# A change to a kernel

A Trainium2 kernel in raw Bass. Each change is traced through the code before it is run; then its result is given, and at the end why.

## The inputs

From the reference program:

~~~python
D_MODEL = 1024
BATCH = 1
SEQ = 512
DEPTH = 1
CHUNK = 64
QBLK = 128
N_HEADS_A = 4
HEAD_DIM_A = 64
V_DIM_A = 2 * HEAD_DIM_A
ATTN_WIDTH = N_HEADS_A * V_DIM_A
CONV_WIDTH = D_MODEL // 2
CONV_K = 31
N_REL_BUCKETS = 32
REL_MAX_DIST = 128
N_GROUPS = 8
EXPERTS_PER_GROUP = 8
N_EXPERTS = N_GROUPS * EXPERTS_PER_GROUP
TOP_K = 2
D_EXPERT = D_MODEL // 2
MOE_BLK = 128
EPS = 1e-6
Q_COLS = N_HEADS_A * 2 * HEAD_DIM_A
K_COLS = N_HEADS_A * 2 * HEAD_DIM_A
V_COLS = ATTN_WIDTH
GLU_COLS = 2 * CONV_WIDTH
GATE_COLS = 2 * D_MODEL
IN_COLS = Q_COLS + K_COLS + V_COLS + GLU_COLS + GATE_COLS
kernel_name = "hybrid_diffattn_conformer_hmoe_block"
_drawn_inputs = setup_inputs
def setup_inputs(seed: int = 0) -> dict:
    key = jax.random.key(seed)
    ks = jax.random.split(key, 26)
    def nrm(k, shape, scale):
        return jax.random.normal(k, shape, jnp.float32) * scale
    L, D = DEPTH, D_MODEL
    return {
        "x": nrm(ks[0], (BATCH, SEQ, D), 1.0),
        "w_in": nrm(ks[1], (L, D, IN_COLS), D ** -0.5),
        "lambda_q1": nrm(ks[2], (L, HEAD_DIM_A), 0.1),
        "lambda_k1": nrm(ks[3], (L, HEAD_DIM_A), 0.1),
        "lambda_q2": nrm(ks[4], (L, HEAD_DIM_A), 0.1),
        "lambda_k2": nrm(ks[5], (L, HEAD_DIM_A), 0.1),
        "g_subln": 1.0 + nrm(ks[6], (L, V_DIM_A), 0.02),
        "rel_bias": nrm(ks[7], (N_REL_BUCKETS, N_HEADS_A), 0.2),
        "w_attn_up": nrm(ks[8], (L, ATTN_WIDTH, D), ATTN_WIDTH ** -0.5),
        "w_dw": nrm(ks[9], (L, CONV_K, CONV_WIDTH), CONV_K ** -0.5),
        "b_dw": nrm(ks[10], (L, CONV_WIDTH), 0.02),
        "g_conv_ln": 1.0 + nrm(ks[11], (L, CONV_WIDTH), 0.02),
        "b_conv_ln": nrm(ks[12], (L, CONV_WIDTH), 0.02),
        "w_conv_pw2": nrm(ks[13], (L, CONV_WIDTH, D), CONV_WIDTH ** -0.5),
        "b_conv_pw2": nrm(ks[14], (L, D), 0.02),
        "w_out": nrm(ks[15], (L, D, D), D ** -0.5),
        "g_mix": 1.0 + nrm(ks[16], (L, D), 0.02),
        "g_ffn": 1.0 + nrm(ks[17], (L, D), 0.02),
        "w_router_group": nrm(ks[18], (L, D, N_GROUPS), D ** -0.5),
        "b_router_group": nrm(ks[19], (L, N_GROUPS), 0.01),
        "w_router_expert": nrm(ks[20], (L, D, N_EXPERTS), D ** -0.5),
        "b_router_expert": nrm(ks[21], (L, N_EXPERTS), 0.01),
        "w_exp_gate": nrm(ks[22], (L, N_EXPERTS, D, D_EXPERT), D ** -0.5),
        "w_exp_up": nrm(ks[23], (L, N_EXPERTS, D, D_EXPERT), D ** -0.5),
        "w_exp_down": nrm(ks[24], (L, N_EXPERTS, D_EXPERT, D), D_EXPERT ** -0.5),
        "g_final": 1.0 + nrm(ks[25], (D,), 0.02),
    }
def setup_inputs(seed=0):
    import zlib
    import numpy as np
    out = dict(_drawn_inputs(seed))
    spreads = {}
    factors = {'g_subln': 10.534,
     'g_conv_ln': 13.082,
     'b_conv_ln': 13.62,
     'b_conv_pw2': 10.194,
     'b_router_group': 25.118,
     'b_router_expert': 30.363,
     'g_final': 7.924,
     'lambda_k2': 2.728,
     'g_ffn': 5.582}
    for name, (base, spread) in spreads.items():
        noise = np.random.default_rng([zlib.crc32(name.encode()), seed]).standard_normal(out[name].shape)
        drawn = base * np.exp(spread * noise) if base else spread * noise
        out[name] = __import__('jax').numpy.asarray(drawn.astype(out[name].dtype))
    for name, factor in factors.items():
        out[name] = (out[name] * factor).astype(out[name].dtype)
    return out
~~~

## The kernel

This version passes the check below. Parts that the changes do not touch are left out, as marked.

~~~python
import math
from contextlib import ExitStack
import numpy as np
import concourse.bass as bass
from concourse import mybir
F32 = mybir.dt.float32
I32 = mybir.dt.int32
U32 = mybir.dt.uint32
ALU = mybir.AluOpType
ACT = mybir.ActivationFunctionType
X = mybir.AxisListType.X
P = 128
SEQ, D = 512, 1024
T = SEQ // P
KD = D // P
CHUNK = 64
HEADS, HD, VD = 4, 64, 128
CW = 512
KC = CW // P
TAPS = 31
BUCKETS, MAX_DIST = 32, 128
GROUPS, EPG = 8, 8
NE = GROUPS * EPG
DE = 512
BLK = 64
AHEAD = 2
MAXB = 80
MINLOOP = 2 * SEQ // BLK - AHEAD
NW = 512
# ... lines 30 to 32 left out
FAR = 1.0e6
# ... lines 34 to 57 left out
    put("pos", np.tile(np.arange(BLK), (P, 1)))
    put("block", np.tile(np.arange(MAXB + 1), (P, 1)))
# ... lines 60 to 64 left out
    put("ahead_slot", np.tile(BLK * np.arange(AHEAD), (P, 1)))
# ... lines 66 to 102 left out
def block_kernel(nc, a, out):
    def ap(name):
        return a[name]
    y_dram = nc.dram_tensor("expert_rows", [4 * SEQ, D // 2], F32, kind="Internal").ap()
    bias_dram = nc.dram_tensor("bias_rows", [HEADS, 5 * P], F32, kind="Internal").ap()
    with ExitStack() as ctx:
        def sb(name, shape, dt=F32):
            return ctx.enter_context(nc.sbuf_tensor("sb_" + name, shape, dt))
        def ps(name, shape):
            return ctx.enter_context(nc.psum_tensor("ps_" + name, shape, F32))
        def sem(name):
            return ctx.enter_context(nc.semaphore(name))
# ... lines 115 to 133 left out
        def const(name, rows=P):
            at, w = CONST[name]
            return consts[0:rows, at:at + w]
# ... lines 137 to 150 left out
        onehot = scratch[:, 512:768].rearrange("p (t s) -> p t s", t=T)
# ... lines 152 to 156 left out
        y_sb = scratch[:, 2816:3840].rearrange("p (b s) -> p b s", b=2)
# ... lines 158 to 162 left out
        def temp(*shape, rows=P):
            n = math.prod(shape)
            place = next(s for s in spare if s[1] + n <= 2048)
            view = place[0][0:rows, place[1]:place[1] + n]
            place[1] += n
            if len(shape) == 2:
                view = view.rearrange("p (a b) -> p a b", b=shape[1])
            if len(shape) == 3:
                view = view.rearrange("p (a b c) -> p a b c", b=shape[1], c=shape[2])
            if len(shape) == 4:
                view = view.rearrange("p (a b c d) -> p a b c d", b=shape[1], c=shape[2], d=shape[3])
            return view
        at_row, ge = temp(2 * T, P), temp(2 * T, MAXB + 1)
        in_block, at_pos = temp(2 * T, MAXB), temp(2 * T, BLK)
        hot_e, hot_sum = temp(2, T, NE), temp(T, NE)
        logits, sel, rank = temp(T, GROUPS + NE), temp(T, GROUPS, EPG), temp(T, NE)
        g_e, hot_g, hot_1, hot_2, le = (temp(T, EPG) for _ in range(5))
        gbest, code, m1, m2, d_e, gden, eden = (temp(T) for _ in range(7))
# ... lines 181 to 186 stand in the diff
        ps_t = ps("aT", [P, 512])
        ps_o = ps("o", [P, 512])
        ps_oT = ps("oT", [P, P])
        ps_gu, ps_rows, ps_hTb = bank
        ps_actT = ps_t
        ps_y, ps_slots = ps_s[:, 0, :], ps_s[:, 1, :]
# ... lines 193 to 199 left out
        link_v = sem("link_v")
# ... lines 201 to 213 left out
        xc_ready, sq_ready = sem("xc_ready"), sem("sq_ready")
        ln_ready, u_ready = sem("ln_ready"), sem("u_ready")
        gate_ready, merged = sem("gate_ready"), sem("merged")
        x2_sq, x2_rms = sem("x2_sq"), sem("x2_rms")
# ... lines 218 to 224 stand in the diff
        place_free = sem("place_free")
        gu_used, down_used = sem("gu_used"), sem("down_used")
        hot_b, rows_done, rows_ready = sem("hot_b"), sem("rows_done"), sem("rows_ready")
# ... lines 228 to 235 stand in the diff
        col = [0]
        def cols(n):
            col[0] += n
            assert col[0] <= 512
# ... lines 240 to 246 left out
        wts = cols(2 * T)
        dest = cols(2 * T)
        small_i = sb("small_i", [P, MAXB], I32)
        count_i = sb("count_i", [1, 1], I32)
        slots = sb("slots", [P, MAXB])
        idx = sb("idx", [P, 2], U32)
        tick = sb("tick", [1, 3])
        onorm = sb("onorm", [P, 2, P])
        sq2 = sb("sq2", [P, 2, SEQ])
        ln = sb("ln", [P, SEQ])
# ... lines 257 to 262 left out
        }
        for j in range(4):
            at = OG + 2 * CW + j * NW
# ... lines 266 to 271 stand in the diff
            return bass.ds(6 * (b & 1) + i, n)
        def chunk(name):
            i = CHUNKS.index(name) % NRING
# ... lines 275 to 289 left out
        block = ctx.enter_context(nc.Block())
        @block.sync
        def _(sp):
            for t in range(T):
                sp.dma_start(x[:, t, :], ap("x")[0, t * P:(t + 1) * P, :]).then_inc(in_x[t], 16)
            sp.wait_ge(in_const, 16)
            sp.wait_ge(in_small, 16 * (len(VEC_ROWS) + 2))
            for n, name in enumerate(CHUNKS):
                if n >= NRING:
                    tile_ready(sp, *LAST_TILE[CHUNKS[n - NRING]])
                if name in ("up", "pw2"):
                    src = ap("w_attn_up" if name == "up" else "w_conv_pw2")[0].rearrange("(c p) n -> p c n", p=P)
                    sp.dma_start(chunk(name), src).then_inc(in_ring[n % NRING], 16)
                else:
                    sp.dma_start(chunk(name), chunk_src[name]).then_inc(in_ring[n % NRING], 16)
                if name == "q":
                    sp.dma_start(g_ffn[:, :], ap("g_ffn")[0].partition_broadcast(P)).then_inc(in_router, 16)
                    sp.dma_start(b_r[:, 0:GROUPS], ap("b_router_group")[0].partition_broadcast(P)).then_inc(in_router, 16)
                    sp.dma_start(b_r[:, GROUPS:], ap("b_router_expert")[0].partition_broadcast(P)).then_inc(in_router, 16)
# ... lines 309 to 315 left out
            def load_sixth(b, i, e):
# ... lines 317 to 323 left out
                sp.dma_start(dst, src).then_inc(in_w[i], 16)
            zero, one = slice(0, 1), slice(1, 2)
            sp.wait_ge(scores_done, STEPS)
            load_sixth(0, 4, zero)
            load_sixth(0, 5, zero)
            sp.wait_ge(merged, KD)
            load_sixth(0, 2, zero)
            load_sixth(0, 3, zero)
            tile_ready(sp, *LAST_TILE["up"])
            for i in (2, 3):
                sp.wait_ge(in_w[i], 16)
                load_sixth(1, i, one)
            tile_ready(sp, "out", 2 * T - 1)
            load_sixth(0, 0, zero)
            load_sixth(0, 1, zero)
# ... lines 339 to 345 stand in the diff
                e = sp.value_load(small_i[0:1, bass.ds(i, 1)], min_val=0, max_val=NE - 1)
                for sixth in range(6):
                    if sixth in (0, 2):
                        sp.wait_ge(gu_used, 2 * i + 1 + sixth // 2)
                    if sixth == 4:
                        sp.wait_ge(down_used, i + 1)
                    sp.wait_ge(in_w[sixth], 16 * i + 32)
# ... lines 353 to 359 stand in the diff
                    .then_inc(in_y[t], 16)
            for t in range(T):
                sp.wait_ge(fin_ready, t + 1)
                sp.dma_start(out[0, t * P:(t + 1) * P, :], x[:, t, :]).then_inc(out_done, 16)
            sp.wait_ge(out_done, 16 * T)
        @block.gpsimd
# ... lines 366 to 372 stand in the diff
            pool.wait_ge(bias_out, 16)
            for h in range(HEADS):
# ... lines 375 to 396 stand in the diff
            def link(ins):
                n_link[0] += 1
                ins.then_inc(link_s, 1)
                act_e.wait_ge(link_s, n_link[0])
# ... lines 401 to 416 left out
            act_e.activation(scratch[0:HEADS, 0:512], ps_s[0:HEADS, 0, :], ACT.Copy).then_inc(rb_ready, 1)
            act_e.activation(scratch[0:HEADS, 512:640], ps_s[0:HEADS, 1, 0:P], ACT.Copy).then_inc(rb_ready, 1)
# ... lines 419 to 433 left out
            for m in range(HEADS):
                tile_ready(act_e, "k", m)
                act_e.activation(kT[:, m, :], bank_of("k", m)[:, :], ACT.Copy).then_inc(copied("k", m), 1)
            for t in range(T):
                tile_ready(act_e, "v", t)
                act_e.activation(v_sb[:, t, :], bank_of("v", t)[:, :], ACT.Copy).then_inc(copied("v", t), 1)
# ... lines 440 to 446 left out
            def copy_aT(s):
# ... lines 448 to 451 left out
                act_e.activation(aT[:, s % 2, 0:n], ps_t[:, 0:n], ACT.Copy).then_inc(aT_ready, 1)
# ... lines 453 to 461 left out
            for s in range(STEPS + 2):
                if 1 <= s <= STEPS:
                    copy_aT(s - 1)
                if s < STEPS:
                    exps(s)
                    tile_ready(act_e, "gate", s)
                    act_e.activation(gates[:, s, :], bank_of("gate", s)[:, :], ACT.Copy).then_inc(copied("gate", s), 1)
# ... lines 469 to 497 left out
            for t in range(T):
                tile_ready(act_e, "hT", 2 * t + 1)
                act_e.activation(h2T(t)[:, 4:8, :], bank_of("hT", 2 * t + 1)[:, :].rearrange("p (c s) -> p c s", s=P),
                                 ACT.Copy).then_inc(copied("hT", 2 * t + 1), 1)
            act_e.wait_ge(g_exp_in, 1)
# ... lines 503 to 509 stand in the diff
                act_e.wait_ge(actT_done, b + 1)
# ... lines 511 to 521 stand in the diff
            for t in range(T):
                act_e.wait_ge(z_ready, t + 1)
                act_e.activation(h2[:, t, :], x[:, t, :], ACT.Square, scale=D ** -0.5,
                                 accum_out=ssq3[:, t:t + 1]).then_inc(z_sq, 1)
                act_e.wait_ge(z_sq, t + 1)
                act_e.activation(rms3[:, t:t + 1], ssq3[:, t:t + 1], ACT.Sqrt, bias=eps_col).then_inc(z_rms, 1)
        @block.vector
        def _(dve):
            n_link = [0]
            def link(ins):
                n_link[0] += 1
                ins.then_inc(link_v, 1)
                dve.wait_ge(link_v, n_link[0])
            dve.memset(small[:, 511:512], EPS).then_inc(eps_set, 1)
            def square_x(t):
                dve.wait_ge(in_x[t], 16)
                dve.tensor_tensor_reduce(out=xn[:, t, :], in0=x[:, t, :], in1=x[:, t, :], scale=1.0 / D, scalar=0.0,
                                         op0=ALU.mult, op1=ALU.add, accum_out=ssq[:, t:t + 1]).then_inc(x_sq, 1)
            def scale_x(t):
                dve.wait_ge(x_rms, t + 1)
                link(dve.reciprocal(rstd[:, t:t + 1], rms[:, t:t + 1]))
                dve.tensor_scalar(xn[:, t, :], x[:, t, :], rstd[:, t:t + 1], None, ALU.mult).then_inc(xn_ready, 1)
# ... lines 544 to 554 left out
            for c in range(1, KD, 2):
                tile_ready(dve, "xT", c)
                dve.tensor_scalar(hT[:, c, :], bank_of("xT", c)[:, :], vec[:, VEC["g_mix"] + c:VEC["g_mix"] + c + 1],
                                  None, ALU.mult).then_inc(copied("xT", c), 1)
# ... lines 559 to 627 left out
            for s in range(STEPS + 2):
# ... lines 629 to 638 left out
                if s == 10:
                    tile_out(dve, "var", 0)
                    link(dve.reciprocal(ln[:, :], ln[:, :]))
                    for c in range(KC):
                        dve.wait_ge(sq_ready, c + 1)
                        dve.tensor_tensor(conv[:, c, :], conv[:, c, :], ln[:, :], ALU.mult).then_inc(ln_ready, 1)
# ... lines 645 to 648 left out
            for m in range(KD):
                dve.wait_ge(gate_ready, 2 * m + 2)
                tile_ready(dve, "yc", m)
                dve.scalar_tensor_tensor(out=gates[:, m + KD, :], in0=bank_of("yc", m)[:, :],
                                         scalar=vec[:, VEC["b_pw2"] + m:VEC["b_pw2"] + m + 1],
                                         in1=gates[:, m + KD, :], op0=ALU.add, op1=ALU.mult).then_inc(copied("yc", m), 1)
# ... lines 655 to 659 left out
                dve.tensor_tensor(gates[:, m, :], gates[:, m, :], gates[:, m + KD, :], ALU.add).then_inc(merged, 1)
            for t in range(T):
                for half in range(2):
                    tile_ready(dve, "out", 2 * t + half)
                    xs = x[:, t, half * NW:(half + 1) * NW]
                    dve.tensor_tensor(xs, xs, bank_of("out", 2 * t + half)[:, :], ALU.add)\
                        .then_inc(copied("out", 2 * t + half), 1)
            dve.wait_ge(in_router, 16 * 5)
            for t in range(T):
                dve.wait_ge(x2_rms, t + 1)
                link(dve.reciprocal(rstd2[:, t:t + 1], rms2[:, t:t + 1]))
                dve.scalar_tensor_tensor(out=h2[:, t, :].rearrange("p (c q) -> p q c", c=KD),
                                         in0=x[:, t, :].rearrange("p (q c) -> p q c", c=KD), scalar=rstd2[:, t:t + 1],
                                         in1=g_ffn[:, :].rearrange("p (q c) -> p q c", c=KD),
                                         op0=ALU.mult, op1=ALU.mult).then_inc(h2_ready, 1)
# ... lines 675 to 678 left out
            NR = GROUPS + NE
            dve.wait_ge(logits_done, 1)
            lg = ps_s[:, 0, 0:T * NR].rearrange("p (t n) -> p t n", n=NR)
            link(dve.tensor_tensor(logits, lg, b_r[:, :].unsqueeze(1).to_broadcast([P, T, NR]), ALU.add))
            def over(v, n):
                return v.unsqueeze(2).to_broadcast([P, v.shape[1], n])
            def first_max(values, best, code, hot):
                link(dve.tensor_reduce(best, values, X, ALU.max))
                link(dve.tensor_tensor(hot, values, over(best, EPG), ALU.is_equal))
                link(dve.scalar_tensor_tensor(out=hot, in0=hot, scalar=-float(EPG), in1=lane8, op0=ALU.mult, op1=ALU.add))
                link(dve.tensor_reduce(code, hot, X, ALU.min))
                link(dve.tensor_tensor(hot, hot, over(code, EPG), ALU.is_equal))
            lane8 = const("lane8").unsqueeze(1).to_broadcast([P, T, EPG])
            first_max(logits[:, :, 0:GROUPS], gbest, code, hot_g)
            dve.tensor_tensor(g_e, logits[:, :, 0:GROUPS], over(gbest, EPG), ALU.subtract).then_inc(g_exp_in, 1)
            group_hot = hot_g.unsqueeze(3).to_broadcast([P, T, GROUPS, EPG])
            link(dve.tensor_tensor(sel, logits[:, :, GROUPS:].rearrange("p t (g j) -> p t g j", g=GROUPS), group_hot,
                                   ALU.mult))
            link(dve.tensor_reduce(le, sel.rearrange("p t g j -> p t j g"), X, ALU.add))
            first_max(le, m1, code, hot_1)
            link(dve.scalar_tensor_tensor(out=le, in0=hot_1, scalar=NEG, in1=le, op0=ALU.mult, op1=ALU.add))
            first_max(le, m2, code, hot_2)
            dve.tensor_tensor(d_e, m2, m1, ALU.subtract).then_inc(e_exp_in, 1)
            for k, hot in enumerate((hot_1, hot_2)):
# ... lines 703 to 767 stand in the diff
            dve.tensor_copy(hTb, ps_hTb[:, :].rearrange("p (c s) -> p c s", s=P)).then_inc(hTb_ready, 1)
# ... lines 769 to 784 stand in the diff
            yb = dense[:, 0:T * 2048].rearrange("p (t k d) -> p t k d", t=T, k=2)
            for t in range(T):
                dve.wait_ge(in_y[t], 16)
                for k in range(2):
                    ins = dve.scalar_tensor_tensor(out=x[:, t, :], in0=yb[:, t, k, :], scalar=wts[:, 2 * t + k:2 * t + k + 1],
                                                   in1=x[:, t, :], op0=ALU.mult, op1=ALU.add)
# ... lines 791 to 795 left out
            for t in range(T):
                dve.wait_ge(z_rms, t + 1)
                link(dve.reciprocal(rstd3[:, t:t + 1], rms3[:, t:t + 1]))
                dve.scalar_tensor_tensor(out=x[:, t, :], in0=x[:, t, :], scalar=rstd3[:, t:t + 1], in1=g_fin[:, :],
                                         op0=ALU.mult, op1=ALU.mult).then_inc(fin_ready, 1)
        @block.tensor
        def _(pe):
            mm = pe.matmul
# ... lines 804 to 808 left out
            def columns(kind, m, name, j, src):
# ... lines 810 to 812 left out
                for c in range(k):
                    last = mm(dst[:, :], w[:, c, j * P:(j + 1) * P], src[:, c, :], start=c == 0, stop=c == k - 1)
                last.then_inc(tile_done, 1)
# ... lines 816 to 819 left out
            for c in range(KC):
                last = pe.transpose(dst[:, P + 32 * c:P + 32 * c + TAPS], taps_row[:, c * P:(c + 1) * P],
                                    ident[0:TAPS, 0:TAPS])
            last.then_inc(tile_done, 1)
# ... lines 824 to 828 left out
            for c in range(KD):
                dst = open_tile("xT", c)
                for t in range(T):
                    last = pe.transpose(dst[:, t * P:(t + 1) * P], xn[:, t, c * P:(c + 1) * P], ident)
                last.then_inc(tile_done, 1)
            for c in range(KD):
                tile_out(pe, "xT", c)
            for kind, name in (("glu_b", "glu_b"), ("glu_a", "glu_a"), ("q", "q"), ("k", "k")):
# ... lines 837 to 839 left out
                if kind == "glu_b":
                    pe.wait_ge(in_strip, 16 * HEADS)
                    for h in range(HEADS):
                        dst = open_tile("strip", h)
                        mm(dst[:, :], const("flip"), strip[:, h, :], start=True, stop=True).then_inc(tile_done, 1)
            chunk_ready(pe, "v")
            for t in range(T):
                dst = open_tile("v", t)
                for c in range(KD):
                    last = mm(dst[:, :], hT[:, c, t * P:(t + 1) * P], chunk("v")[:, c, :], start=c == 0, stop=c == KD - 1)
                last.then_inc(tile_done, 1)
            def scores(s):
# ... lines 852 to 859 left out
                for m in range(2):
                    last = mm(ps_s[:, m, 0:n], qT[m * HD:(m + 1) * HD, h, i * P:(i + 1) * P],
                              kT[m * HD:(m + 1) * HD, h, 0:n], start=True, stop=True)
                last.then_inc(scores_done, 1)
            def transpose_a(s):
# ... lines 865 to 867 left out
                for j in range(s % T + 1):
                    last = pe.transpose(ps_t[:, j * P:(j + 1) * P], a_sb[:, s % 2, j * P:(j + 1) * P], ident)
                last.then_inc(aT_done, 1)
            def products(s):
# ... lines 872 to 875 left out
                for j in range(i + 1):
                    tile_out(pe, "v", j)
                    last = mm(ps_o[:, 0:P], aT[:, s % 2, j * P:(j + 1) * P],
# ... lines 879 to 885 left out
            for s in range(STEPS + 2):
# ... lines 887 to 893 left out
                if s == 5:
                    pe.wait_ge(conv_step, KC * TAPS)
                    dst = open_tile("mean", 0)
                    for c in range(KC):
                        last = mm(dst[:, :], const("ones"), conv[:, c, :], start=c == 0, stop=c == KC - 1)
                    last.then_inc(tile_done, 1)
                if s == 8:
                    dst = open_tile("var", 0)
                    for c in range(KC):
                        pe.wait_ge(sq_ready, c + 1)
                        last = mm(dst[:, :], const("ones"), sq2[:, c % 2, :], start=c == 0, stop=c == KC - 1)
                        if c < KC - 1:
                            last.then_inc(var_step, 1)
                    last.then_inc(tile_done, 1)
# ... lines 908 to 921 left out
            for t in range(T):
                for half in range(2):
                    dst = open_tile("out", 2 * t + half)
                    w = chunk(f"o{half}")
                    for c in range(KD):
                        last = mm(dst[:, :], gates[:, c, t * P:(t + 1) * P], w[:, c, :], start=c == 0, stop=c == KD - 1)
                    last.then_inc(tile_done, 1)
            pe.wait_ge(in_router, 16 * 5)
            NR = GROUPS + NE
            def router(t):
                tile_out(pe, "hT", 2 * t)
                tile_out(pe, "hT", 2 * t + 1)
                for c in range(KD):
                    last = mm(ps_s[:, 0, t * NR:(t + 1) * NR], h2T(t)[:, c, :], w_r[:, c, :], start=c == 0, stop=c == KD - 1)
                if t == T - 1:
                    last.then_inc(logits_done, 1)
            for t in range(T):
                pe.wait_ge(h2_ready, t + 1)
                for half in range(2):
                    dst = open_tile("hT", 2 * t + half)
                    for c in range(4):
                        last = pe.transpose(dst[:, c * P:(c + 1) * P], h2[:, t, (4 * half + c) * P:(4 * half + c + 1) * P], ident)
                    last.then_inc(tile_done, 1)
                if t:
                    router(t - 1)
            router(T - 1)
# ... lines 948 to 959 stand in the diff
            mm(ps_t[0:NE, 128:129], ident[0:NE, 0:NE], eblk, start=False, stop=True)
# ... lines 961 to 970 stand in the diff
                        last = mm(ps_rows[g * BLK:(g + 1) * BLK, :], onehot[:, t, :], h2[:, t, g * NW:(g + 1) * NW],
                                  start=t == 0, stop=t == T - 1)
                if tiles[-1] == T - 1:
                    last.then_inc(rows_done, 1)
            def transpose_rows():
# ... lines 976 to 982 stand in the diff
            transpose_rows()
            def block_products(b, parity):
                pe.wait_ge(hTb_ready, b + 1)
                for half in range(2):
                    pe.wait_ge(in_w[2 * half], 16 * b + 16)
                    pe.wait_ge(in_w[2 * half + 1], 16 * b + 16)
                    for c in range(4):
                        for g in range(2):
                            last = mm(ps_gu[g * BLK:(g + 1) * BLK, :].rearrange("p (a n) -> p a n", a=2),
                                      hTb[:, c, half * BLK:(half + 1) * BLK],
                                      weights[:, place(parity, 2 * half, 2), c, g * 256:(g + 1) * 256],
                                      start=half + c == 0, stop=half * c == 3)
                    last.then_inc(gu_used, 1)
                pe.wait_ge(hot_b, b + 2)
                gather(range(T - 1))
                pe.wait_ge(act_ready, b + 1)
                for c in range(2):
                    last = pe.transpose(ps_actT[:, c * P:(c + 1) * P], act[:, c * P:(c + 1) * P], ident)
                last.then_inc(actT_done, 1)
                gather([T - 1])
                pe.wait_ge(actT_ready, b + 1)
                for half in range(2):
                    pe.wait_ge(in_w[4 + half], 16 * b + 16)
                    for j in range(2):
                        for g in range(2):
                            last = mm(ps_y[g * BLK:(g + 1) * BLK, :], actT[:, j, half * BLK:(half + 1) * BLK],
                                      weights[:, place(parity, 4 + half), 2 * j + g, :],
                                      start=half + j == 0, stop=half * j == 1)
                    if half == 0:
                        pe.wait_ge(rows_ready, b + 2)
                        transpose_rows()
# ... lines 1014 to 1019 stand in the diff
                    block_products(2 * i + parity + AHEAD, parity)
            with pe.If((nblk & 1) > 0):
                block_products(nblk + (AHEAD - 1), 0)
_INS = ["x", "w_in", "lambda_q1", "lambda_k1", "lambda_q2", "lambda_k2", "g_subln", "rel_bias", "w_attn_up", "w_dw",
        "b_dw", "g_conv_ln", "b_conv_ln", "w_conv_pw2", "b_conv_pw2", "w_out", "g_mix", "g_ffn", "w_router_group",
        "b_router_group", "w_router_expert", "b_router_expert", "w_exp_gate", "w_exp_up", "w_exp_down", "g_final"]
def kernel(**inputs):
# ... lines 1027 to 1036 left out
    out = nc.dram_tensor("out_0", (1, SEQ, D), F32, kind="ExternalOutput").ap()
# ... lines 1038 to 1040 left out
~~~

## The check

Each version is built for the chip and then run in the instruction-level simulator with its race detector on. The run must end, and the outputs must be finite and agree with the reference within bounds. A version can fail by a data race, a semaphore race, a deadlock, NaN or inf, wrong values, a read of memory that it has not written, or a refusal by the build. The simulator fills memory that was never written with NaN and refuses most reads of bytes that still belong to an earlier tile.

## Change 1, to the kernel above

~~~diff
--- before.py
+++ after.py
@@ -181,6 +181,7 @@
         eblk_b, table_m = temp(P, rows=NE), temp(MAXB, rows=NE)
         ecount, eblk, eend, ecmp = temp(1, rows=NE), temp(1, rows=NE), temp(1, rows=NE), temp(SEQ // BLK, rows=NE)
         over_64, extra = temp(T, AHEAD), temp(AHEAD)
+        slot_of = temp(2 * T)
         first_slot, dest64, dblk, dpos = temp(NE), temp(2 * T), temp(2 * T), temp(2 * T)
         bank = [ps(f"proj{i}", [P, 512]) for i in range(NBANK)]
         ps_s = ps("scores", [P, 2, 512])
@@ -218,7 +219,7 @@
         h2_ready = sem("h2_ready")
         logits_done, g_exp_in, g_exp = sem("logits_done"), sem("g_exp_in"), sem("g_exp")
         e_exp_in, e_exp = sem("e_exp_in"), sem("e_exp")
-        hot_ready, count_done = sem("hot_ready"), sem("count_done")
+        hot_ready, count_done, rank_done = sem("hot_ready"), sem("count_done"), sem("rank_done")
         nblk_ready, start_done = sem("nblk_ready"), sem("start_done")
         table_in, table_done, slots_in, slots_done = sem("table_in"), sem("table_done"), sem("slots_in"), sem("slots_done")
         in_w = [sem(f"in_w{i}") for i in range(6)]
@@ -228,8 +229,9 @@
         hTb_done, hTb_ready = sem("hTb_done"), sem("hTb_ready")
         gsig_ready, act_ready = sem("gsig_ready"), sem("act_ready")
         actT_done, actT_ready = sem("actT_done"), sem("actT_ready")
-        y_free, y_ready, idx_ready, y_out = sem("y_free"), sem("y_ready"), sem("idx_ready"), sem("y_out")
-        routed = sem("routed")
+        y_free, y_ready, idx_ready = sem("y_free"), sem("y_ready"), sem("idx_ready")
+        y_out = [sem(f"y_out{i}") for i in range(2)]
+        listed = sem("listed")
         loop_v = sem("loop_v")
         in_gfin, in_y = sem("in_gfin"), [sem(f"in_y{t}") for t in range(T)]
         z_ready, z_sq, z_rms, fin_ready, out_done = sem("z_ready"), sem("z_sq"), sem("z_rms"), sem("fin_ready"), sem("out_done")
@@ -266,6 +268,8 @@
             chunk_src[f"g{j}"] = w_in[:, :, at:at + NW]
         w_out = ap("w_out")[0].rearrange("(c p) n -> p c n", p=P)
         chunk_src["o0"], chunk_src["o1"] = w_out[:, :, 0:NW], w_out[:, :, NW:D]
+        def of_parity(b):
+            return slice(b % 2, b % 2 + 1) if isinstance(b, int) else bass.ds(b & 1, 1)
         def place(b, i, n=1):
             if isinstance(b, int):
                 return slice(6 * (b % 2) + i, 6 * (b % 2) + i + n)
@@ -339,7 +343,7 @@
             for i in (4, 5, 0, 1):
                 sp.wait_ge(in_w[i], 16)
                 load_sixth(1, i, one)
-            sp.wait_ge(routed, 1)
+            sp.wait_ge(listed, 1)
             sp.dma_start(g_fin[:, :], ap("g_final").partition_broadcast(P)).then_inc(in_gfin, 16)
             nblk = sp.value_load(count_i[0:1, 0:1], min_val=MINLOOP, max_val=MAXB - AHEAD)
             with sp.Fori(0, nblk) as i:
@@ -353,7 +357,8 @@
                     if sixth == 0:
                         sp.sem_inc(place_free, 1)
                     load_sixth(i + AHEAD, sixth, bass.ds(e, 1))
-            sp.wait_ge(y_out, 16 * nblk + 16 * AHEAD)
+            sp.wait_ge(y_out[0], 16 * ((nblk + AHEAD + 1) // 2))
+            sp.wait_ge(y_out[1], 16 * ((nblk + AHEAD) // 2))
             for t in range(T):
                 dst = dense[:, t * 2048:(t + 1) * 2048]
                 sp.dma_start(dst, y_dram[4 * t * P:4 * (t + 1) * P, :].rearrange("(p r) n -> p (r n)", r=4))\
@@ -366,7 +371,6 @@
         def _(pool):
             pool.memset(pad[:, :, 0:TAPS - 1], 0.0).then_inc(pad_zero, 1)
             pool.memset(tick[:, 0:2], 0.0).then_inc(tick_set, 1)
-            pool.memset(tick[:, 2:3], 0.0).then_inc(y_free, 1)
             pool.wait_ge(tick_set, 1)
             pool.wait_ge(rb_ready, 2)
             pool.dma_start(bias_dram, scratch[0:HEADS, 0:5 * P]).then_inc(bias_out, 16)
@@ -375,22 +379,31 @@
                 row = bias_dram[h, 0:SEQ]
                 pool.dma_start(strip[:, h, :], bass.AP(tensor=row.tensor, offset=row.offset, ap=[[1, P], [1, SEQ]]))\
                     .then_inc(in_strip, 16)
-            pool.wait_ge(routed, 1)
-            def scatter(b):
+            def scatter(b, parity):
                 pool.wait_ge(y_ready, b + 1)
                 pool.wait_ge(tick_set, b + 1)
                 pool.tensor_tensor(tick[:, 1:2], tick[:, 0:1], tick[:, 0:1], ALU.mult).then_inc(tick_set, 1)
                 pool.indirect_dma_start(
-                    out=y_dram, out_offset=bass.IndirectOffsetOnAxis(ap=idx[:, 0:1], axis=0),
-                    in_=y_sb[:, 0, :], in_offset=None, bounds_check=4 * SEQ - 1, oob_is_err=False).then_inc(y_out, 16)
-                pool.wait_ge(y_out, 16 * b + 16)
-                pool.wait_ge(y_free, b + 1)
+                    out=y_dram, out_offset=bass.IndirectOffsetOnAxis(ap=idx[:, parity:parity + 1], axis=0),
+                    in_=y_sb[:, parity, :], in_offset=None, bounds_check=4 * SEQ - 1,
+                    oob_is_err=False).then_inc(y_out[parity], 16)
+            def release(b, parity, count):
+                pool.wait_ge(y_out[parity], 16 * count)
+                if not (isinstance(b, int) and b == 0):
+                    pool.wait_ge(y_free, b)
                 pool.tensor_tensor(tick[:, 2:3], tick[:, 0:1], tick[:, 0:1], ALU.mult).then_inc(y_free, 1)
-            for b in range(AHEAD):
-                scatter(b)
+            scatter(0, 0)
+            scatter(1, 1)
+            release(0, 0, 1)
+            pool.wait_ge(listed, 1)
             nblk = pool.value_load(count_i[0:1, 0:1], min_val=MINLOOP, max_val=MAXB - AHEAD)
-            with pool.Fori(0, nblk) as i:
-                scatter(i + AHEAD)
+            with pool.Fori(0, nblk // 2) as i:
+                scatter(2 * i + 2, 0)
+                release(2 * i + 1, 1, i + 1)
+                scatter(2 * i + 3, 1)
+                release(2 * i + 2, 0, i + 2)
+            with pool.If((nblk & 1) > 0):
+                scatter(nblk + (AHEAD - 1), 0)
         @block.scalar
         def _(act_e):
             n_link = [0]
@@ -503,7 +516,6 @@
             act_e.activation(g_e, g_e, ACT.Exp).then_inc(g_exp, 1)
             act_e.wait_ge(e_exp_in, 1)
             act_e.activation(d_e, d_e, ACT.Exp).then_inc(e_exp, 1)
-            act_e.wait_ge(routed, 1)
             def block_scalar(b):
                 act_e.wait_ge(gu_used, 2 * b + 2)
                 act_e.activation(gsig, ps_gu[:, 0:256], ACT.Silu).then_inc(gsig_ready, 1)
@@ -511,11 +523,14 @@
                 act_e.activation(actT, ps_actT[:, 0:256].rearrange("p (c s) -> p c s", s=P), ACT.Copy)\
                     .then_inc(actT_ready, 1)
                 act_e.wait_ge(down_used, b + 1)
-                act_e.wait_ge(y_free, b + 1)
+                if not isinstance(b, int):
+                    act_e.wait_ge(y_free, b - 1)
                 act_e.wait_ge(idx_ready, b + 1)
-                act_e.activation(y_sb[:, 0, :], ps_y, ACT.Copy).then_inc(y_ready, 1)
+                act_e.activation(y_sb[:, of_parity(b), :].rearrange("p a s -> p (a s)"), ps_y, ACT.Copy)\
+                    .then_inc(y_ready, 1)
             for b in range(AHEAD):
                 block_scalar(b)
+            act_e.wait_ge(listed, 1)
             nblk = act_e.value_load(count_i[0:1, 0:1], min_val=MINLOOP, max_val=MAXB - AHEAD)
             with act_e.Fori(0, nblk) as i:
                 block_scalar(i + AHEAD)
@@ -703,65 +718,71 @@
                 link(dve.tensor_tensor(hot_e[:, k].rearrange("p t (g j) -> p t g j", g=GROUPS), group_hot,
                                        hot.unsqueeze(2).to_broadcast([P, T, GROUPS, EPG]), ALU.mult))
             dve.tensor_tensor(hot_sum, hot_e[:, 0], hot_e[:, 1], ALU.add).then_inc(hot_ready, 1)
-            dve.wait_ge(g_exp, 1)
-            link(dve.tensor_reduce(gden, g_e, X, ALU.add))
-            dve.wait_ge(e_exp, 1)
-            link(dve.tensor_scalar(eden, d_e, 1.0, None, ALU.add))
-            link(dve.tensor_tensor(eden, eden, gden, ALU.mult))
-            w_tk = wts.rearrange("p (t k) -> p t k", k=2)
-            link(dve.reciprocal(w_tk[:, :, 0], eden))
-            link(dve.tensor_tensor(w_tk[:, :, 1], w_tk[:, :, 0], d_e, ALU.mult))
+            pos8 = const("pos").unsqueeze(1).to_broadcast([P, 2 * T, BLK])
+            pos4 = const("pos").unsqueeze(1).to_broadcast([P, T, BLK])
+            ranks = ps_o[:, 0:T * NE].rearrange("p (t e) -> p t e", t=T)
             dve.wait_ge(count_done, 1)
             link(dve.tensor_copy(ecount, ps_t[0:NE, 0:1]))
             link(dve.tensor_scalar(ecmp, const("block", NE)[:, 0:SEQ // BLK], float(BLK), ecount, ALU.mult, ALU.is_lt))
             link(dve.tensor_reduce(eblk, ecmp, X, ALU.add))
             link(dve.tensor_scalar(eblk, eblk, const("ahead", NE), 0.0, ALU.subtract, ALU.max))
             dve.tensor_scalar(eblk_b, const("ones", NE), eblk, None, ALU.mult).then_inc(nblk_ready, 1)
+            dve.wait_ge(rank_done, 1)
+            link(dve.tensor_tensor(onehot, over(ranks[:, :, 0], BLK), pos4, ALU.is_equal))
+            dve.tensor_tensor(onehot, onehot, over(hot_sum[:, :, 0], BLK), ALU.mult).then_inc(hot_b, 1)
             dve.wait_ge(start_done, 1)
+            link(dve.tensor_scalar(eend, ps_t[0:NE, 128:129], 0.0, None, ALU.add))
+            dve.tensor_scalar(table_m, const("block", NE)[:, 0:MAXB], eend, None, ALU.is_ge).then_inc(table_in, 1)
+            link(dve.tensor_copy(count_i[0:1, 0:1], ps_t[0:1, 192:193]))
             link(dve.tensor_scalar(first_slot, ps_t[:, 64:64 + NE], float(BLK), float(AHEAD * BLK), ALU.mult, ALU.add))
-            link(dve.tensor_scalar(eend, ps_t[0:NE, 128:129], 0.0, None, ALU.add))
-            link(dve.tensor_copy(count_i[0:1, 0:1], ps_t[0:1, 192:193]))
-            dve.tensor_scalar(table_m, const("block", NE)[:, 0:MAXB], eend, None, ALU.is_ge).then_inc(table_in, 1)
-            link(dve.tensor_tensor(extra, first_slot[:, 0:AHEAD], const("ahead_slot"), ALU.subtract))
-            link(dve.tensor_scalar(extra, extra, -float(BLK), None, ALU.add))
-            link(dve.tensor_copy(first_slot[:, 0:AHEAD], const("ahead_slot")))
-            ranks = ps_o[:, 0:T * NE].rearrange("p (t e) -> p t e", t=T)
-            link(dve.tensor_scalar(over_64, ranks[:, :, 0:AHEAD], float(BLK), None, ALU.is_ge))
-            link(dve.tensor_tensor(over_64, over_64, extra.unsqueeze(1).to_broadcast([P, T, AHEAD]), ALU.mult))
-            link(dve.tensor_tensor(rank, ps_o[:, 0:T * NE].rearrange("p (t e) -> p t e", t=T),
-                                   first_slot.unsqueeze(1).to_broadcast([P, T, NE]), ALU.add))
-            link(dve.tensor_tensor(rank[:, :, 0:AHEAD], rank[:, :, 0:AHEAD], over_64, ALU.add))
-            d_tk = dest.rearrange("p (t k) -> p t k", k=2)
-            for k in range(2):
-                link(dve.tensor_tensor(hot_sum, hot_e[:, k], rank, ALU.mult))
-                link(dve.tensor_reduce(d_tk[:, :, k], hot_sum, X, ALU.add))
-            blocks64 = const("block").unsqueeze(1).to_broadcast([P, 2 * T, MAXB + 1])
-            link(dve.tensor_scalar(dest64, dest, 1.0 / BLK, None, ALU.mult))
-            link(dve.tensor_tensor(ge, over(dest64, MAXB + 1), blocks64, ALU.is_ge))
-            link(dve.tensor_reduce(dblk, ge, X, ALU.add))
-            link(dve.scalar_tensor_tensor(out=dpos, in0=dblk, scalar=-float(BLK), in1=dest, op0=ALU.mult, op1=ALU.add))
-            link(dve.tensor_scalar(dpos, dpos, float(BLK), None, ALU.add))
-            link(dve.tensor_tensor(in_block, ge[:, :, 0:MAXB], ge[:, :, 1:MAXB + 1], ALU.subtract))
-            pos8 = const("pos").unsqueeze(1).to_broadcast([P, 2 * T, BLK])
-            link(dve.tensor_tensor(at_pos, over(dpos, BLK), pos8, ALU.is_equal))
-            link(dve.tensor_tensor(at_row[:, :, 0:BLK], at_pos, over(const("row"), BLK), ALU.mult))
-            dve.tensor_copy(at_row[:, :, BLK:P], at_row[:, :, 0:BLK]).then_inc(slots_in, 1)
-            dve.wait_ge(slots_done, 1)
-            link(dve.tensor_scalar(slots[:, :], ps_slots[:, 0:MAXB], 0.0, FAR, ALU.is_equal, ALU.mult))
-            link(dve.scalar_tensor_tensor(out=slots[:, :], in0=ps_slots[:, 0:MAXB], scalar=const("half"), in1=slots[:, :],
-                                          op0=ALU.add, op1=ALU.add))
             dve.wait_ge(table_done, 1)
             link(dve.tensor_scalar(small_i[0:1, :], ps_t[0:1, 256:256 + MAXB], float(NE - 1), None, ALU.min))
+            dve.engine_nop().then_inc(listed, 1)
+            link(dve.scalar_tensor_tensor(out=extra, in0=first_slot[:, 0:AHEAD], scalar=-float(BLK),
+                                          in1=const("ahead_slot"), op0=ALU.add, op1=ALU.subtract))
+            link(dve.tensor_copy(first_slot[:, 0:AHEAD], const("ahead_slot")))
+            link(dve.scalar_tensor_tensor(out=over_64, in0=ranks[:, :, 0:AHEAD], scalar=float(BLK),
+                                          in1=extra.unsqueeze(1).to_broadcast([P, T, AHEAD]),
+                                          op0=ALU.is_ge, op1=ALU.mult))
+            link(dve.tensor_tensor(rank, ranks, first_slot.unsqueeze(1).to_broadcast([P, T, NE]), ALU.add))
+            link(dve.tensor_tensor(rank[:, :, 0:AHEAD], rank[:, :, 0:AHEAD], over_64, ALU.add))
+            for k in range(2):
+                link(dve.tensor_tensor(hot_e[:, k], hot_e[:, k], rank, ALU.mult))
+                link(dve.tensor_reduce(slot_of.rearrange("p (t k) -> p t k", k=2)[:, :, k], hot_e[:, k], X, ALU.add))
+            dve.tensor_scalar(dest, slot_of, -float(BLK), None, ALU.add).then_inc(loop_v, 2)
+            def prepare_slots():
+                blocks64 = const("block").unsqueeze(1).to_broadcast([P, 2 * T, MAXB + 1])
+                link(dve.tensor_scalar(dest64, slot_of, 1.0 / BLK, None, ALU.mult))
+                link(dve.tensor_tensor(ge, over(dest64, MAXB + 1), blocks64, ALU.is_ge))
+                link(dve.tensor_reduce(dblk, ge, X, ALU.add))
+                link(dve.scalar_tensor_tensor(out=dpos, in0=dblk, scalar=-float(BLK), in1=slot_of,
+                                              op0=ALU.mult, op1=ALU.add))
+                link(dve.tensor_scalar(dpos, dpos, float(BLK), None, ALU.add))
+                link(dve.tensor_tensor(in_block, ge[:, :, 0:MAXB], ge[:, :, 1:MAXB + 1], ALU.subtract))
+                link(dve.tensor_tensor(at_pos, over(dpos, BLK), pos8, ALU.is_equal))
+                link(dve.tensor_tensor(at_row[:, :, 0:BLK], at_pos, over(const("row"), BLK), ALU.mult))
+                dve.tensor_copy(at_row[:, :, BLK:P], at_row[:, :, 0:BLK]).then_inc(slots_in, 1)
+            def take_slots():
+                dve.wait_ge(slots_done, 1)
+                link(dve.tensor_scalar(slots[:, :], ps_slots[:, 0:MAXB], 0.0, FAR, ALU.is_equal, ALU.mult))
+                link(dve.scalar_tensor_tensor(out=slots[:, :], in0=ps_slots[:, 0:MAXB], scalar=const("half"),
+                                              in1=slots[:, :], op0=ALU.add, op1=ALU.add))
+            def weigh_choices():
+                dve.wait_ge(g_exp, 1)
+                link(dve.tensor_reduce(gden, g_e, X, ALU.add))
+                dve.wait_ge(e_exp, 1)
+                link(dve.tensor_scalar(eden, d_e, 1.0, None, ALU.add))
+                link(dve.tensor_tensor(eden, eden, gden, ALU.mult))
+                w_tk = wts.rearrange("p (t k) -> p t k", k=2)
+                link(dve.reciprocal(w_tk[:, :, 0], eden))
+                link(dve.tensor_tensor(w_tk[:, :, 1], w_tk[:, :, 0], d_e, ALU.mult))
             hot_k = onehot2.rearrange("p t k s -> p (t k) s")
             def next_onehot(before, after):
-                if before is not None:
-                    dve.wait_ge(loop_v, before)
+                dve.wait_ge(loop_v, before)
                 dve.tensor_tensor(hot_k, over(dest, BLK), pos8, ALU.is_equal).then_inc(loop_v, 1)
                 dve.wait_ge(loop_v, after)
                 dve.tensor_scalar(dest, dest, -float(BLK), None, ALU.add).then_inc(loop_v, 1)
                 dve.tensor_tensor(onehot, onehot2[:, :, 0, :], onehot2[:, :, 1, :], ALU.add).then_inc(hot_b, 1)
-            dve.engine_nop().then_inc(routed, 1)
-            next_onehot(None, 1)
             dve.wait_ge(rows_done, 1)
             dve.tensor_copy(rows_sb, ps_rows[:, :]).then_inc(rows_ready, 1)
             dve.wait_ge(hTb_done, 1)
@@ -769,16 +790,22 @@
             def block_vector(b, block_slots):
                 dve.wait_ge(rows_done, b + 1)
                 next_onehot(2 * b + 2, 2 * b + 3)
+                if isinstance(b, int) and b == 0:
+                    prepare_slots()
                 dve.wait_ge(gsig_ready, b + 1)
                 dve.tensor_tensor(act, gsig, ps_gu[:, 256:512], ALU.mult).then_inc(act_ready, 1)
                 dve.wait_ge(rows_done, b + 2)
                 dve.tensor_copy(rows_sb, ps_rows[:, :]).then_inc(rows_ready, 1)
                 dve.wait_ge(hTb_done, b + 2)
                 dve.tensor_copy(hTb, ps_hTb[:, :].rearrange("p (c s) -> p c s", s=P)).then_inc(hTb_ready, 1)
-                dve.wait_ge(y_free, b + 1)
-                dve.tensor_copy(idx[:, 0:1], block_slots).then_inc(idx_ready, 1)
+                if isinstance(b, int) and b == 0:
+                    take_slots()
+                if not isinstance(b, int):
+                    dve.wait_ge(y_free, b - 1)
+                dve.tensor_copy(idx[:, of_parity(b)], block_slots).then_inc(idx_ready, 1)
             for b in range(AHEAD):
                 block_vector(b, slots[:, b:b + 1])
+            weigh_choices()
             nblk = dve.value_load(count_i[0:1, 0:1], min_val=MINLOOP, max_val=MAXB - AHEAD)
             with dve.Fori(0, nblk) as i:
                 block_vector(i + AHEAD, slots[:, AHEAD:][:, bass.ds(i, 1)])
@@ -948,12 +975,13 @@
             ones, before = const("ones"), const("before")
             pe.wait_ge(hot_ready, 1)
             for t in range(T):
-                mm(ps_t[0:NE, 0:1], hot_sum[:, t, :], ones[:, 0:1], start=t == 0, stop=t == T - 1)
-            for t in range(T):
-                for u in range(t + 1):
-                    last = mm(ps_o[:, t * NE:(t + 1) * NE], ones if u < t else before, hot_sum[:, u, :],
-                              start=u == 0, stop=u == t)
+                last = mm(ps_t[0:NE, 0:1], hot_sum[:, t, :], ones[:, 0:1], start=t == 0, stop=t == T - 1)
             last.then_inc(count_done, 1)
+            mm(ps_o[:, 0:T * NE], before, hot_sum.rearrange("p t e -> p (t e)"), start=True, stop=False)
+            for u in range(T - 1):
+                last = mm(ps_o[:, (u + 1) * NE:T * NE].rearrange("p (t e) -> p t e", e=NE), ones,
+                          hot_sum[:, u:u + 1, :].to_broadcast([P, T - 1 - u, NE]), start=False, stop=u == T - 2)
+            last.then_inc(rank_done, 1)
             pe.wait_ge(nblk_ready, 1)
             mm(ps_t[:, 64:64 + NE], eblk_b, before[0:NE, 0:NE], start=True, stop=True)
             mm(ps_t[0:NE, 128:129], before[0:NE, 0:NE], eblk, start=True, stop=False)
@@ -961,10 +989,11 @@
             mm(ps_t[0:1, 192:193], eblk, ones[0:NE, 0:1], start=True, stop=True).then_inc(start_done, 1)
             pe.wait_ge(table_in, 1)
             mm(ps_t[0:1, 256:256 + MAXB], ones[0:NE, 0:1], table_m, start=True, stop=True).then_inc(table_done, 1)
-            pe.wait_ge(slots_in, 1)
-            for j in range(2 * T):
-                last = mm(ps_slots[:, 0:MAXB], at_row[:, j, :], in_block[:, j, :], start=j == 0, stop=j == 2 * T - 1)
-            last.then_inc(slots_done, 1)
+            def slot_rows():
+                pe.wait_ge(slots_in, 1)
+                for j in range(2 * T):
+                    last = mm(ps_slots[:, 0:MAXB], at_row[:, j, :], in_block[:, j, :], start=j == 0, stop=j == 2 * T - 1)
+                last.then_inc(slots_done, 1)
             def gather(tiles=range(T)):
                 for t in tiles:
                     for g in range(2):
@@ -976,7 +1005,6 @@
                 for c in range(4):
                     last = pe.transpose(ps_hTb[:, c * P:(c + 1) * P], rows_sb[:, c * P:(c + 1) * P], ident)
                 last.then_inc(hTb_done, 1)
-            pe.wait_ge(routed, 1)
             pe.wait_ge(hot_b, 1)
             gather()
             pe.wait_ge(rows_ready, 1)
@@ -1014,6 +1042,9 @@
                 last.then_inc(down_used, 1)
             for b in range(AHEAD):
                 block_products(b, b)
+                if b == 0:
+                    slot_rows()
+            pe.wait_ge(listed, 1)
             nblk = pe.value_load(count_i[0:1, 0:1], min_val=MINLOOP, max_val=MAXB - AHEAD)
             with pe.Fori(0, nblk // 2) as i:
                 for parity in range(2):
~~~

### Trace

1. Hunks in order.
- New temp `slot_of` [P, 8].
- New semaphores `rank_done`, `y_out[0..1]`, `listed`; `routed` is gone.
- `of_parity(b)` selects slot `b % 2`.
- SP waits on `listed`, then on both `y_out`.
- Pool drops the first `y_free` increment, splits `scatter` and `release`, and loops in pairs.
- ACT writes `y_sb[:, parity]` and waits `y_free >= b-1` only in the loop.
- DVE builds block 0's `onehot` from `ranks`, reorders routing, defers `prepare_slots`, `take_slots`, `weigh_choices`, and writes `idx[:, parity]`.
- PE computes ranks in four matmuls and moves `slot_rows` after block 0.

2. Are the ranks right? The first matmul writes `ps_o[:, 0:256]` with `start=True`, all 128 partitions. Then u = 0, 1, 2 add column totals of tile u into columns 64:256, 128:256, 192:256. The Trainium skill (PSUM — Partial Sum Buffer) states that the first matmul clears the bank's bits and sets those of the columns it writes, so the later ones add. Tile t receives its own prefix plus tiles 0..t-1, as before. The moving operand has a zero step in a free dim; the Trainium skill does not say whether the build accepts that, so this stays a build risk.

3. Is block 0's one-hot right? Old: `dest == pos`, where expert 0 has slot = rank for rank < 64. New: `(ranks[:, :, 0] == pos4) * hot_sum[:, :, 0]`, shape [P, 4, 64], matching `onehot` (256 columns). `hot_sum` is no longer overwritten. This relies on `ahead_slot[0] = 0`, which `BLK * np.arange(AHEAD)` gives. DVE reads `ps_o` after `rank_done`. PE meanwhile writes only `ps_t` and `ps_rows`.

4. PSUM `ps_t`. DVE reads `ecount` after `count_done`; PE's next `ps_t` write waits `nblk_ready`. After `start_done`, DVE reads columns 128:129 under `link`, then issues `table_m` with `table_in`. It then reads `ps_t[0:1, 192:193]` and `ps_t[:, 64:128]`. PE, released by `table_in`, writes `ps_t[0:1, 256:336]`. The old order had `first_slot`, `eend` and `count_i` all linked before `table_in`. The new order puts two reads after it:
`dve.tensor_scalar(table_m, ...).then_inc(table_in, 1)`
`link(dve.tensor_copy(count_i[0:1, 0:1], ps_t[0:1, 192:193]))`
`link(dve.tensor_scalar(first_slot, ps_t[:, 64:64 + NE], ...))`
against `pe.wait_ge(table_in, 1)` and `mm(ps_t[0:1, 256:256 + MAXB], ...)`. `ps_t` is [P, 512] fp32, 2048 bytes, one bank. The write touches partition 0, quadrant 0; both reads touch quadrant 0. `dve.wait_ge(table_done, 1)` stands after both reads, so it orders nothing for them. PE has no wait between `table_in` and the matmul. PE's matmul starts at the completion of `table_m`; DVE issues its first read right behind `table_m`, with no wait on PE. The Trainium skill (PSUM — Partial Sum Buffer) states that a TensorE write and a VectorE read on one bank and quadrant collide even at disjoint columns. This is an unordered bank conflict on every schedule.

5. `loop_v`. `dest` increments by 2, matching the two increments of the removed `next_onehot(None, 1)`. Block 0 waits 2 and 3 and leaves 4; block 1 waits 4 and 5. No wait on 1 remains. `dest = slot_of - 64` equals the old value after one step. `prepare_slots` reads `slot_of`, written under `link`, so the stepping of `dest` does not disturb it.

6. Does the deferred slot path deadlock? DVE block 0: `rows_done >= 1`, `hot_b` to 2, `slots_in`, then `act_ready`, `rows_ready` 2, `hTb_done >= 2`, `take_slots`. PE block 0 needs `hot_b` 2, `act_ready` 1, `actT_ready` 1, `rows_ready` 2, then runs `slot_rows`, whose `slots_in` is long set. `idx_ready` 1 follows, ACT copies y. No cycle. `ps_slots` is bank 1 of `ps_s` and `ps_y` bank 0, so they do not collide. The temps come from `spare`, whose definition is left out; whether they overlap buffers used in blocks 0 and 1 cannot be read.

7. `y_free`. Release n (block n) brings it to n+1. ACT block 2 waits 1, which is release(0), after `y_out[0] >= 16`, so slot 0 is free. Block 3 waits 2, release(1) with `y_out[1] >= 16`. Pool trip i = 0: scatter(2), release(1), scatter(3), release(2) with `y_out[0] >= 32`. Scatter(2) needs `y_ready` 3, needing only `y_free` 1. With nblk = 14 the last trip i = 6 scatters 14, releases 13, scatters 15, releases 14; ACT block 15 needs 14, from release(13). With nblk = 15 block 16 needs 15, from release(14), parity 0. Each `y_out` has one DMA in flight, since scatter(b+2) follows `y_ready`, which follows release(b). SP totals: 16 blocks give 128 and 128; 17 blocks give 144 and 128, matching the waits.

8. Is `ps_y` reuse still ordered? ACT copies y of block 0 after `idx_ready`; PE's down matmul of block 1 waits `actT_ready >= 2`, raised by a later ACT instruction that itself waited on `actT_done`. The printed structure is unchanged, and the copy precedes it in ACT's FIFO queue. The deferral only delays this chain.

9. `listed` against `routed`. `count_i` and `small_i` are linked before `engine_nop`, and SP, Pool, ACT and PE all wait `listed` before `value_load`. PE's first gather waits `hot_b` 1 only, reading `onehot` and `h2`, both complete by then. `ps_actT` aliases `ps_t`: its first write waits `act_ready` 1, after the linked `small_i` read. The `g_fin` load now starts earlier; its buffer definition is left out.

10. `weigh_choices` runs after block 1, reading `g_e`, `d_e` after their semaphores, and outside it `wts` is read only in the final combine. `hot_e` is overwritten in place after `hot_sum` was consumed: `hot_ready` is awaited by PE, and `count_done` follows it. Closed.

11. Weighing. The ranks, counts and parity scheme check out. The zero-step matmul operand is a possible build refusal, not established. The fault in step 4 is certain from printed lines: the `table` matmul into `ps_t` is unordered with two DVE reads of the same bank and quadrant. The forecast is a PSUM bank conflict reported as a data race.

Verdict before the run: it fails with a data race (chance of passing: 17 in 100).

### Result

The version failed with a data race.

~~~text
PsumBankConflict: PSUM bank conflict (core 0): PE WRITE(ps_aT) and the earlier DVE READ(ps_aT) both use PSUM bank 5, partitions 0-31, and nothing orders them: the earlier instruction is DVE instruction #398 and engine PE is only synchronized with DVE instructions through #397.
Prior Instruction I-1646 : DVE TensorCopy out=[dt.int32@sb_count_i_set:[[1, 1], [1, 1]]] in=[dt.float32@ps_aT_set+192:[[512, 1], [1, 1]]]  update:S[link_v]++1
Current Instruction I-2819 :  PE Matmult wait:S[table_in]>=1 out=[dt.float32@ps_aT_set+256:[[512, 1], [1, 80]]] in=[dt.float32@sb_strip_set+640:[[2048, 64], [1, 80]], dt.float32@sb_consts_set+256:[[1445, 64], [1, 1]]] start_tensor_calc=True stop_tensor_calc=True tile_size=(64, 32) tile_position=(0, 0)  update:S[table_done]++1
~~~

## Trying a fix

Step 4 found this fault. PE's `Matmult` waits only for `table_in` and writes `ps_aT` at 256; DVE's `TensorCopy`, instruction #398, reads offset 192, while PE is ordered only through #397, `table_m`. A repair must signal `table_in` after both that read and the `first_slot` read.

~~~diff
--- before.py
+++ after.py
@@ -733,7 +733,7 @@
             dve.wait_ge(start_done, 1)
             link(dve.tensor_scalar(eend, ps_t[0:NE, 128:129], 0.0, None, ALU.add))
-            dve.tensor_scalar(table_m, const("block", NE)[:, 0:MAXB], eend, None, ALU.is_ge).then_inc(table_in, 1)
             link(dve.tensor_copy(count_i[0:1, 0:1], ps_t[0:1, 192:193]))
             link(dve.tensor_scalar(first_slot, ps_t[:, 64:64 + NE], float(BLK), float(AHEAD * BLK), ALU.mult, ALU.add))
+            dve.tensor_scalar(table_m, const("block", NE)[:, 0:MAXB], eend, None, ALU.is_ge).then_inc(table_in, 1)
             dve.wait_ge(table_done, 1)
             link(dve.tensor_scalar(small_i[0:1, :], ps_t[0:1, 256:256 + MAXB], float(NE - 1), None, ALU.min))
~~~

All three reads of `ps_t` made after `start_done` are now linked before `table_m` raises `table_in`, so the table matmul follows each of them. No count, wait or tile changes, and no new cycle arises. The remaining risk is a second fault hidden by the first: the earlier `g_fin` load and the deferred slot temps rest on left-out definitions. The known fault is closed, so passing is more likely than not. Chance of passing: 77 in 100.

The patched version passed the check.

The pass confirms that raising `table_in` after both late reads removes the conflict, and that the earlier `g_fin` load and the deferred slot temps, whose definitions are left out, raise no fault in the simulator; the patched version was not run on a chip. The patch cures the fault. It gives up one overlap, the table matmul beside those two reads, and keeps the rest of the change. The "must" in the try is too strict: a separate semaphore, raised after both reads and awaited by PE before the table matmul, would order them as well. The three reads that the try counts are those before the wait on `table_done`; a fourth, into `small_i`, follows that wait and is ordered by it.

## Why change 1 failed

The deciding rule comes from the Trainium skill (PSUM — Partial Sum Buffer): two engines on one bank and quadrant must be ordered, even at disjoint columns. Before the change the `first_slot`, `eend` and `count_i` reads were all linked before `table_in` was raised.

A chip would be harmed whenever the accesses overlap in time (not run): the page states that a collision raises an error and that readers mostly get wrong data, here the block count or the slot bases.

The trace in hindsight. Step 4 decided it, naming the pair and the rule. Step 10 does not name the reader of `hot_e` in "`hot_e` is overwritten in place after `hot_sum` was consumed: `hot_ready` is awaited by PE": PE reads `hot_sum`, not `hot_e`. The reader of `hot_e` is DVE's add into `hot_sum`, complete before the overwrite through `hot_ready`, `count_done` and DVE's wait on it. Step 2's doubt about the zero-step operand is settled: the build accepted it. Step 8 leaned on "structure is unchanged" and queue order. Steps 6 and 9 left `spare` and `g_fin` open as left-out lines; the patched version keeps those lines and passes, so the simulator finds no fault there.

To carry over. When a change moves a semaphore increment earlier on one engine, list every PSUM access left after it and compare its bank and quadrant with the accesses that the increment releases on other engines. A pair on the same bank and quadrant needs another ordering; different columns do not protect it.
